# A change to a kernel

A Trainium2 kernel in raw Bass. Each change is traced through the code before it is run; then its result is given, and at the end why.

## The inputs

From the reference program:

~~~python
D_MODEL = 1024
BATCH = 1
SEQ = 512
DEPTH = 1
CTX_LEN = 256
GRID_W = 64
N_MOD = 6
POOL_WINDOWS = (2, 4, 8, 16)
N_POOL_GROUPS = len(POOL_WINDOWS)
POOL_GROUP_DIM = D_MODEL // 8
D_POOL = N_POOL_GROUPS * POOL_GROUP_DIM
HEAD_DIM = 64
N_HEADS = D_MODEL // HEAD_DIM
D_RWKV = N_HEADS * HEAD_DIM
N_DIR = 2
LORA_W = 64
LORA_A = 64
LORA_G = 128
SHORT_CONV = 3
D_CONV = 3 * D_RWKV + N_DIR * LORA_W + N_DIR * LORA_A + LORA_G
N_BRANCHES = 2
D_IN = D_POOL + D_CONV + N_BRANCHES * D_MODEL
GN_EPS = 64e-5
RMS_EPS = 1e-6
DECAY_OFFSET = 0.5
N_GROUPS = 4
EXPERTS_PER_GROUP = 8
N_EXPERTS = N_GROUPS * EXPERTS_PER_GROUP
TOP_K = 2
D_EXPERT = D_MODEL // 4
kernel_name = 'hybrid_pool_rwkv7_hmoe_dit'
_drawn_inputs = setup_inputs
def setup_inputs(seed: int = 0) -> dict:
    key = jax.random.key(seed)
    ks = iter(jax.random.split(key, 40))
    L = DEPTH
    def nrm(shape, scale):
        return jax.random.normal(next(ks), shape, jnp.float32) * scale
    conv_base = jnp.array([0.25, 0.5, 0.25], jnp.float32)[None, :, None]
    return {
        'x': nrm((BATCH, SEQ, D_MODEL), 1.0),
        'c': nrm((BATCH, D_MODEL), 1.0),
        'ctx': nrm((BATCH, CTX_LEN, D_MODEL), 1.0),
        'c_ctx': nrm((D_MODEL,), 1.0),
        'ada_w': nrm((L, D_MODEL, N_MOD * D_MODEL), 0.5 * D_MODEL ** -0.5),
        'ada_b': nrm((L, N_MOD * D_MODEL), 0.02),
        'norm_gains': 1.0 + nrm((L, 4, D_MODEL), 0.05),
        'w_in': nrm((L, D_MODEL, D_IN), D_MODEL ** -0.5),
        'conv_w': conv_base + nrm((L, SHORT_CONV, D_CONV), 0.05),
        'pool_w': nrm((L, N_POOL_GROUPS, POOL_GROUP_DIM, POOL_GROUP_DIM), POOL_GROUP_DIM ** -0.5),
        'pool_scale': 1.0 + nrm((L, D_POOL), 0.05),
        'pool_proj': nrm((L, D_POOL, D_MODEL), D_POOL ** -0.5),
        'w0': jax.random.uniform(next(ks), (L, N_DIR, D_RWKV), jnp.float32, -6.0, 0.0),
        'w2': nrm((L, N_DIR, LORA_W, D_RWKV), 0.1),
        'a0': nrm((L, N_DIR, D_RWKV), 0.5),
        'a2': nrm((L, N_DIR, LORA_A, D_RWKV), 0.1),
        'g2': nrm((L, LORA_G, D_RWKV), LORA_G ** -0.5),
        'k_k': 0.85 + nrm((L, D_RWKV), 0.05),
        'k_a': 1.0 + nrm((L, D_RWKV), 0.05),
        'r_k': nrm((L, N_HEADS, HEAD_DIM), 0.1),
        'lnx_w': 1.0 + nrm((L, D_RWKV), 0.05),
        'lnx_b': nrm((L, D_RWKV), 0.02),
        'rwkv_proj': nrm((L, D_RWKV, D_MODEL), D_RWKV ** -0.5),
        'w_out': nrm((L, D_MODEL, D_MODEL), D_MODEL ** -0.5),
        'router_group_w': nrm((L, D_MODEL, N_GROUPS), D_MODEL ** -0.5),
        'router_group_b': nrm((L, N_GROUPS), 0.01),
        'router_expert_w': nrm((L, D_MODEL, N_EXPERTS), D_MODEL ** -0.5),
        'router_expert_b': nrm((L, N_EXPERTS), 0.01),
        'expert_w_gate': nrm((L, N_EXPERTS, D_MODEL, D_EXPERT), D_MODEL ** -0.5),
        'expert_w_up': nrm((L, N_EXPERTS, D_MODEL, D_EXPERT), D_MODEL ** -0.5),
        'expert_w_down': nrm((L, N_EXPERTS, D_EXPERT, D_MODEL), D_EXPERT ** -0.5),
    }
def setup_inputs(seed=0):
    import zlib
    import numpy as np
    out = dict(_drawn_inputs(seed))
    spreads = {}
    factors = {'lnx_b': 3.52}
    for name, (base, spread) in spreads.items():
        noise = np.random.default_rng([zlib.crc32(name.encode()), seed]).standard_normal(out[name].shape)
        drawn = base * np.exp(spread * noise) if base else spread * noise
        out[name] = __import__('jax').numpy.asarray(drawn.astype(out[name].dtype))
    for name, factor in factors.items():
        out[name] = (out[name] * factor).astype(out[name].dtype)
    return out
~~~

## The kernel

This version passes the check below. Parts that the changes do not touch are left out, as marked.

~~~python
from contextlib import ExitStack
import concourse.bass as bass
import numpy as np
from concourse import mybir
F32 = mybir.dt.float32
U32 = mybir.dt.uint32
I32 = mybir.dt.int32
ALU = mybir.AluOpType
ACT = mybir.ActivationFunctionType
AX = mybir.AxisListType
ds = bass.ds
P = 128
D = 1024
KT = D // P
SEQ, CTX = 512, 256
TOK = CTX + SEQ
HD = 64
C = 64
CTX_CHUNKS, LAT_CHUNKS = CTX // C, SEQ // C
# ... lines 20 to 22 left out
NG, EPG, NE = 4, 8, 32
FE = 256
# ... lines 25 to 60 left out
class Order:
    def __init__(self, sem, names):
        self.sem, self.names = sem, names
        self.at = {n: k + 1 + len(names) for k, n in enumerate(names)}
        self.next = 0
    def start(self, engine):
        engine.sem_inc(self.sem, len(self.names))
    def done(self, name, ins):
        assert self.names[self.next % len(self.names)] == name, (name, self.names[self.next % len(self.names)])
        self.next += 1
        ins.then_inc(self.sem, 1)
    def value(self, name, i=0, back=0):
        return i * len(self.names) + (self.at[name] - back * len(self.names))
def modulation(nc, g, I):
    with ExitStack() as ctx:
        sb = lambda n, s, d=F32: ctx.enter_context(nc.sbuf_tensor(n, s, d))
        sem = lambda n: ctx.enter_context(nc.semaphore(n))
        cvec = sb("cvec", [P, 2, KT])
        sig = sb("csig", [P, 2, KT])
# ... lines 80 to 87 left out
        ps = [ctx.enter_context(nc.psum_tensor(f"mod_ps{k}", [P, 512], F32)) for k in range(2)]
        pt = [ctx.enter_context(nc.psum_tensor(f"mod_pt{k}", [P, 4, P], F32)) for k in range(4)]
        small, wload, silu_ready, lhs_ready = sem("small"), [sem("wload0"), sem("wload1")], sem("silu"), sem("lhs")
        block_done, evac, turned, rest_out, mod_ready = sem("block_done"), sem("evac"), sem("turned"), [sem("ro0"), sem("ro1")], sem("mod_ready")
# ... lines 92 to 94 left out
            def _(sp):
                sp.dma_start(cvec[:, :, :], I["cvecs"]).then_inc(small, 16)
                sp.dma_start(bias[:, :], I["ada_b"]).then_inc(small, 16)
                sp.dma_start(g["masks"][:, :, :], I["masks"]).then_inc(small, 16)
                sp.dma_start(g["chan"][:, :], I["chan"]).then_inc(small, 16)
                with sp.Fori(0, ADA_N // 2) as i:
                    for u in range(2):
                        at = sp.snap(i * 2 * P * KT * 512 + u * P * KT * 512)
                        sp.wait_ge(block_done, i * 2)
                        sp.dma_start(w[:, u, :, :], flat(I["ada_w"], at, P * KT * 512).rearrange("(p k n) -> p k n", p=P, k=KT)).then_inc(wload[u], 16)
            @block.scalar
            def _(act):
                act.wait_ge(small, 64)
                act.activation(sig[:, :, :], cvec[:, :, :], ACT.Sigmoid).then_inc(silu_ready, 1)
# ... lines 109 to 157 left out
            def _(pool):
                with pool.Fori(0, (ADA_N - NF) // 2) as i:
                    for u in range(2):
                        blk = pool.snap(i * 1024 + u * 512)
                        pool.wait_ge(evac, i * 2 + NF + u + 1)
                        pool.dma_start(g["mod_rows"][:, ds(blk, 512)], rest[:, u, :]).then_inc(rest_out[u], 16)
                for u in range(2):
                    pool.wait_ge(rest_out[u], (ADA_N - NF) // 2 * 16)
def norm_and_turn(nc, g, I):
    with ExitStack() as ctx:
        sb = lambda n, s, d=F32: ctx.enter_context(nc.sbuf_tensor(n, s, d))
        sem = lambda n: ctx.enter_context(nc.semaphore(n))
# ... lines 170 to 177 left out
        summed, root, normed, turned, evac = sem("summed"), sem("root"), sem("normed"), sem("x_turned"), sem("x_evac")
        meaned = sem("meaned")
        with nc.Block() as block:
            @block.sync
            def _(sp):
                for t in range(NT):
                    src = I["ctx"][t * P:t * P + P, :] if t < CTX // P else I["x"][(t - 2) * P:(t - 1) * P, :]
                    sp.dma_start(xs[:, t, :], src).then_inc(loaded[t], 16)
            @block.scalar
            def _(act):
                for t in range(NT):
                    act.wait_ge(loaded[t], 16)
                    act.activation(sq[:, :], xs[:, t, :], ACT.Square, accum_out=st[:, 0, t:t + 1])
                    act.drain().then_inc(summed, 1)
                act.wait_ge(meaned, 1)
                act.activation(st[:, 2, :], st[:, 1, :], ACT.Sqrt).then_inc(root, 1)
            @block.vector
            def _(dve):
# ... lines 196 to 200 left out
                for t in range(NT + 1):
# ... lines 202 to 205 left out
                    if t >= 1:
                        s = t - 1
                        which = 1 if s < CTX // P else 0
                        scale = g["mod"][:, KT:2 * KT, which:which + 1].to_broadcast([P, KT, P])
# ... lines 210 to 213 left out
                        dve.tensor_tensor(g["hT"][:, :, s * P:s * P + P], tmp[:, :, :], shift, ALU.add)
                        dve.drain()
            @block.tensor
            def _(pe):
                for t in range(NT):
                    pe.wait_ge(normed, t + 1)
                    if t >= 2:
                        pe.wait_ge(evac, t - 1)
                    for k in range(KT):
                        last = pe.transpose(pt[t % 2][:, k, :], xn[:, t % 2, k * P:k * P + P], g["ident"])
                    last.then_inc(turned, 1)
def low_rank_inputs(nc, g, I):
    with ExitStack() as ctx:
        sb = lambda n, s, d=F32: ctx.enter_context(nc.sbuf_tensor(n, s, d))
        sem = lambda n: ctx.enter_context(nc.semaphore(n))
        w = sb("lr_w", [P, 3, KT, P])
        y = sb("lr_y", [P, 3, TOK])
        ps = [[ctx.enter_context(nc.psum_tensor(f"lr_ps{j}{k}", [P, 512], F32)) for k in range(2)] for j in range(3)]
        wl, mm, cv = sem("lr_loaded"), sem("lr_mm"), sem("lr_conv")
        hT, xw, xa, xg, chan = g["hT"], g["xw"], g["xa"], g["xg"], g["chan"]
        with nc.Block() as block:
            @block.sync
            def _(sp):
                sp.dma_start(w[:, :, :, :], I["w_lr"]).then_inc(wl, 16)
            @block.tensor
            def _(pe):
                pe.wait_ge(wl, 16)
                for j in range(3):
                    for part, (a, n) in enumerate(((CTX, SEQ), (0, CTX))):
                        if j == 2 and part == 1:
                            continue
                        for k in range(KT):
                            last = pe.matmul(ps[j][part][:, 0:n], w[:, j, k, :], hT[:, k, a:a + n], start=(k == 0), stop=(k == KT - 1))
                    last.then_inc(mm, 1)
# ... lines 248 to 270 left out
            def _(act):
                act.wait_ge(cv, 1)
                for d in range(2):
                    h = slice(64 * d, 64 * d + 64)
                    act.activation(xw[h, d, :], y[h, 0, :], ACT.Tanh)
                act.wait_ge(cv, 3)
                act.activation(xg[:, :], y[:, 2, CTX:TOK], ACT.Sigmoid)
def prepare(nc, g, I):
    with ExitStack() as ctx:
        sb = lambda n, s, d=F32: ctx.enter_context(nc.sbuf_tensor(n, s, d))
        sem = lambda n: ctx.enter_context(nc.semaphore(n))
# ... lines 282 to 302 left out
        pe_s, act_s, dve_s, pool_s = sem("pr_pe"), sem("pr_act"), sem("pr_dve"), sem("pr_pool")
        stored = [sem("pr_st0"), sem("pr_st1")]
        vstored = sem("pr_vst")
        hT, heads = g["hT"], g["mask"]("heads")
        pe_o = Order(pe_s, ["k", "r", "v", "a0", "a1", "w0", "w1", "norm", "bonus"])
        act_o = Order(act_s, ["tap_k", "tap_r", "ksq", "tap_v", "sig_a0", "sig_a1", "sig_w0", "sig_w1", "exp0", "rnorm", "exp1"])
        dve_o = Order(dve_s, ["conv_k", "kraw", "conv_r", "conv_v", "kds", "cum0", "cum1", "guard", "kk", "dec0", "dec1", "bonus"])
        pool_o = Order(pool_s, ["kd0", "kd1"])
# ... lines 311 to 316 left out
        with nc.Block() as block:
# ... lines 318 to 430 left out
            def _(pool):
                pool_o.start(pool)
                with pool.Fori(0, KT // 2) as i:
                    for u in range(2):
                        m = i * 2 + u
                        pool.wait_ge(dve_s, dve_o.value("kraw", m))
                        for d in range(2):
                            pool.wait_ge(act_s, act_o.value(f"sig_a{d}", m))
                            pool.tensor_tensor(kd[:, d, :], rate[:, d, :], k_ka[:, :], ALU.mult)
                            pool.drain()
                            pool_o.done(f"kd{d}", pool.tensor_tensor(kd[:, d, :], kd[:, d, :], k_rest[:, :], ALU.add))
            @block.vector
            def _(dve):
# ... lines 444 to 450 left out
                with dve.Fori(0, KT // 2) as i:
                    for u in range(2):
# ... lines 453 to 457 left out
                        for name in ("k", "r", "v"):
                            _j, y, b, bc, q = mixed[name]
                            dve.wait_ge(act_s, act_o.value(f"tap_{name}", m))
                            todo = [(b, CTX, SEQ)] + ([(bc, 0, CTX)] if bc is not None else [])
                            for tap in (0, 2):
                                for s, a, n in todo:
                                    dst = y[:, a + 1:a + n] if tap == 0 else y[:, a:a + n - 1]
                                    src = s[:, 0:n - 1] if tap == 0 else s[:, 1:n]
# ... lines 466 to 475 left out
                        dve.wait_ge(pool_s, pool_o.value("kd1", m))
# ... lines 477 to 479 left out
                        for d in range(2):
                            f = slice(None, None, 1 if d == 0 else -1)
                            rs = reset[:, d, :, :].rearrange("p c t -> p (c t)")
                            dve.wait_ge(act_s, act_o.value(f"sig_w{d}", m))
# ... lines 484 to 486 left out
                        dve.wait_ge(pe_s, pe_o.value("norm", m))
# ... lines 488 to 490 left out
                        dve.wait_ge(act_s, act_o.value("rnorm", m))
                        dve_o.done("kk", dve.tensor_tensor(kk[:, :], kraw[:, :], rnorm[:, :], ALU.mult))
                        for d in range(2):
# ... lines 494 to 496 left out
                            dve.wait_ge(act_s, act_o.value(f"exp{d}", m))
                            dve.wait_ge(stored[d], (m + 1) * 32)
# ... lines 499 to 503 left out
                            dve_o.done(f"dec{d}", dve.tensor_tensor(BK[:, d, :, 1, :], chunks(kd[:, d, :]), chunks(e_out[:, :]), ALU.mult))
                        dve.wait_ge(pe_s, pe_o.value("bonus", m))
                        dve_o.done("bonus", dve.tensor_tensor(g["bonus"][:, ds(mreg, 1), :], B_BONUS[:, :].unsqueeze(1), v[:, lat].unsqueeze(1), ALU.mult))
def recurrence(nc, g, part, S):
    n = (CTX_CHUNKS, LAT_CHUNKS)[part]
    first = (0, CTX_CHUNKS)[part]
    with_y = part == 1
    H = KT // 2
    with ExitStack() as ctx:
        sb = lambda nm, s, d=F32: ctx.enter_context(nc.sbuf_tensor(f"{nm}_{part}", s, d))
        sem = lambda nm: ctx.enter_context(nc.semaphore(f"{nm}_{part}"))
# ... lines 515 to 530 stand in the diff
            stages += [f"G{b}", f"X{b}", f"Tt{b}"]
        stages += ["G32", "X32", "X", "U"] + ["Y"] * with_y + ["S"]
# ... lines 533 to 540 stand in the diff
            return bank[4 * d + 2 * (stages.index(stage) % 2) + h]
        with nc.Block() as block:
            @block.sync
            def _(sp):
                NO, NV, NY = P * 2 * C, P * C, P * KT * C
                for d in range(2):
                    if with_y:
                        sp.sem_inc(y_stored[d], 16)
                sp.wait_ge(cleared, 1)
# ... lines 550 to 571 left out
                with sp.Fori(0, n - 1) as i:
# ... lines 573 to 576 left out
                    turned = [sp.snap(pe_o.value(f"Vt.1@{d}", i)) for d in range(2)]
# ... lines 578 to 581 left out
                    for d in range(2):
                        sp.wait_ge(pe_s, turned[d])
                        load(d, early, loaded_early[d], at_o[d], at_v[d])
                    for d in range(2):
                        sp.wait_ge(pe_s, used[d])
                        load(d, late, loaded_late[d], at_o[d], at_v[d])
                    if with_y:
                        for d in range(2):
                            sp.wait_ge(dve_s, y_ready[d])
                            store(d, at_y[d])
                if with_y:
                    for d in range(2):
                        sp.wait_ge(dve_s, dve_o.value(f"Y.1@{d}", n - 1))
# ... lines 595 to 598 left out
            def _(pe):
                pe_o.start(pe)
                pe.wait_ge(cleared, 1)
                with pe.Fori(0, n) as i:
                    I_ = g["ident"]
                    def free(stage, d, h):
# ... lines 605 to 608 left out
                        pe.wait_ge(o.sem, o.value(f"{old}.{h}@{d}", i, back))
                    def products(stage, d, h, terms):
                        out = ps(stage, d, h)
                        for q in range(H):
                            p = H * h + q
                            for j, (lhs, rhs) in enumerate(terms):
                                last = pe.matmul(out[:, q, :], lhs(p), rhs(p), start=(j == 0), stop=(j == len(terms) - 1))
                        pe_o.done(f"{stage}.{h}@{d}", last)
                    def turns(stage, d, h, src):
                        out = ps(stage, d, h)
                        for q in range(H):
                            last = pe.transpose(out[:, q, :], src[:, H * h + q, :], I_)
                        pe_o.done(f"{stage}.{h}@{d}", last)
                    def on_act(name, d, h):
                        pe.wait_ge(act_s, act_o.value(f"{name}.{h}@{d}", i))
# ... lines 624 to 629 stand in the diff
                            if stage == "B" and h == 0:
                                pe.wait_ge(loaded_early[d], (i + 1) * 16 * (1 + 2 * len(early)))
                            free(stage, d, h)
                            products(stage, d, h, [(m(bd[d][stage]), lambda p: KR[d][:, p, :, :].rearrange("p b t -> p (b t)"))])
                    for stage, x in (("Bt", "B"), ("Kt", "Kh"), ("Vt", "V")):
                        for d, h in dh:
                            free(stage, d, h)
                            turns(stage, d, h, bd[d][x])
                    for d, h in dh:
                        free("T1", d, h)
                        on_dve("Tt1", d, h)
                        turns("T1", d, h, W[d]["Tt"])
                    for b in (*LEVELS, 32):
                        for d, h in dh:
                            free(f"G{b}", d, h)
                            if b == 2:
# ... lines 646 to 652 stand in the diff
                            if b > 2:
                                on_act(f"Tt{b // 2}", d, h)
                            lhs, rhs = ("Tt", "G") if b < 32 else ("G", "Tt")
                            products(f"X{b}", d, h, [(m(W[d][lhs]), m(W[d][rhs]))])
                        if b < 32:
                            for d, h in dh:
                                free(f"Tt{b}", d, h)
                                on_dve(f"X{b}", d, h)
                                turns(f"Tt{b}", d, h, W[d]["T"])
                    for d, h in dh:
                        if h == 0:
                            pe.wait_ge(loaded_late[d], (i + 1) * 16 * 2 * len(late))
                        pe.wait_ge(dve_s, dve_o.value(f"S.{h}@{d}", i, 1))
# ... lines 666 to 671 left out
                    if with_y:
                        for d, h in dh:
                            free("Y", d, h)
                            on_act("U", d, h)
                            products("Y", d, h, [(m(S[d]), m(bd[d]["R"])), (m(W[d]["U"]), m(W[d]["Arb"])), (m(W[d]["Vt"]), m(W[d]["Ark"]))])
                    for d, h in dh:
                        free("S", d, h)
                        on_act("U", d, h)
                        products("S", d, h, [(m(W[d]["Bt"]), m(W[d]["U"])), (m(W[d]["Kt"]), m(W[d]["Vt"]))])
            @block.scalar
# ... lines 682 to 687 stand in the diff
                                act.wait_ge(pe_s, pe_o.value(f"{stage}.{h}@{d}", i))
                                act_o.done(f"{stage}.{h}@{d}", act.activation(half(W[d][dst], h), ps(stage, d, h)[:, :, :], ACT.Copy, scale=scale))
# ... lines 690 to 700 stand in the diff
                for d in range(2):
                    for x in early + late:
                        dve.memset(bd[d][x][:, :, :], 0.0)
                dve.drain().then_inc(cleared, 1)
                mask = lambda nm: g["mask"](nm).unsqueeze(1).to_broadcast([P, H, P])
                wide = lambda nm: g["mask"](nm).rearrange("p (a t) -> p a t", a=2).unsqueeze(1).to_broadcast([P, H, 2, C])
                spread = lambda x: x.unsqueeze(2).to_broadcast([P, H, 2, C])
                four = lambda x: x.rearrange("p h (a t) -> p h a t", a=2)
                dh = [(d, h) for d in range(2) for h in range(2)]
                with dve.Fori(0, n) as i:
                    dve.drain()
                    for d in range(2):
                        chunk = dve.snap(i + first) if d == 0 else dve.snap(i * -1 + (first + n - 1))
                        dve.tensor_copy(PC[:, d, :], g["decay_end"][:, d, ds(chunk, 1), :].rearrange("p a i -> p (a i)"))
# ... lines 715 to 734 stand in the diff
                            dve.sem_inc(x_seen, 1)
                            mk = mask(f"{sets[d][3]}{b}" if b < 32 else sets[d][4]).bitcast(U32)
                            dve_o.done(f"X{b}.{h}@{d}", dve.copy_predicated(half(W[d]["T" if b < 32 else "Tt"], h), mk, src[:, :, :]))
                    if with_y:
                        for d, h in dh:
                            if h == 0:
                                dve.wait_ge(y_stored[d], (i + 1) * 16)
                            src = product("Y", d, h)
                            for hh in range(2):
                                q = slice(64 * hh, 64 * hh + 64)
                                last = dve.tensor_copy(yc[d][q, H * h:H * h + H, :], src[q, :, q])
                            dve_o.done(f"Y.{h}@{d}", last)
                    for d, h in dh:
                        src = product("S", d, h)
# ... lines 749 to 751 left out
def read_out(nc, g, I, ry):
    with ExitStack() as ctx:
        sb = lambda n, s, d=F32: ctx.enter_context(nc.sbuf_tensor(n, s, d))
        sem = lambda n: ctx.enter_context(nc.semaphore(n))
# ... lines 756 to 766 left out
        with nc.Block() as block:
            @block.sync
            def _(sp):
                sp.dma_start(g2[:, :], I["g2"]).then_inc(loaded, 16)
                for k in range(KT):
                    for d in range(2):
                        src = g["y_chunks"][d:d + 1, :].rearrange("a (c p i t) -> (a p) i c t", c=LAT_CHUNKS, p=P, i=KT)
                        sp.dma_start(y[:, d, k, :].rearrange("p (c t) -> p c t", t=C), src[:, k, :, :]).then_inc(y_loaded[k // (KT // 2)], 16)
# ... lines 775 to 796 left out
            def _(act):
                for j in range(N + 2):
# ... lines 799 to 803 left out
                    if j >= 2:
# ... lines 805 to 810 left out
                        act.activation(rs[:, t % 2, :], rs[:, t % 2, :], ACT.Exp, scale=-0.5).then_inc(rs_s, 1)
# ... lines 812 to 835 left out
def pooling(nc, g, I, py):
    NT = SEQ // P
    with ExitStack() as ctx:
        sb = lambda n, s, d=F32: ctx.enter_context(nc.sbuf_tensor(n, s, d))
        sem = lambda n: ctx.enter_context(nc.semaphore(n))
# ... lines 841 to 844 left out
        ps = [ctx.enter_context(nc.psum_tensor(f"pl_ps{k}", [P, SEQ], F32)) for k in range(8)]
# ... lines 846 to 849 left out
            def _(sp):
                sp.dma_start(w[:, :, :], I["w_pool"]).then_inc(loaded, 16)
                sp.dma_start(pw[:, :, :], I["pool_w"]).then_inc(loaded, 16)
                for j in range(4):
                    if j >= 2:
                        sp.wait_ge(d_ps, j - 1)
                    sp.dma_start(box[:, j % 2, :, :], I["pool_box"][j]).then_inc(boxed[j % 2], 16)
# ... lines 857 to 872 left out
            def _(dve):
                for t in range(NT):
                    dve.wait_ge(u_ps, t + 1)
                    dve.tensor_copy(u[:, t, :], ps[t][:, :]).then_inc(u_sb, 1)
                for j in range(4):
                    dve.wait_ge(d_ps, j + 1)
                    if j >= 2:
                        dve.wait_ge(y_ps, j - 1)
                    dve.tensor_copy(diff[:, j % 2, :], ps[4 + j % 2][:, :]).then_inc(d_sb, 1)
            @block.scalar
            def _(act):
                for j in range(4):
                    act.wait_ge(y_ps, j + 1)
                    act.activation(py[:, j, :], ps[j][:, :], ACT.Copy, scale=g["chan"][:, 41 + j:42 + j])
MG = 2 * KT + 4 + KT
def merge(nc, g, I, py, ry, merged):
    with ExitStack() as ctx:
        sb = lambda n, s, d=F32: ctx.enter_context(nc.sbuf_tensor(n, s, d))
        sem = lambda n: ctx.enter_context(nc.semaphore(n))
        w = sb("mg_w", [P, 2, MG, P])
        sig = sb("mg_sig", [P, 2, 2, SEQ])
        ps = [[ctx.enter_context(nc.psum_tensor(f"mg_ps{u}{k}", [P, SEQ], F32)) for k in range(4)] for u in range(2)]
        loaded = [sem("mg_loaded0"), sem("mg_loaded1")]
        pe_s, act_s, dve_s = sem("mg_pe"), sem("mg_act"), sem("mg_dve")
        pe_o = Order(pe_s, ["gp", "gr", "pp", "rp"])
        act_o = Order(act_s, ["gp", "gr"])
        dve_o = Order(dve_s, ["pp", "rp", "out"])
        hT = g["hT"]
# ... lines 901 to 903 left out
            def _(sp):
                for u in range(2):
                    sp.dma_start(w[:, u, :, :], I["w_merge"][u].rearrange("p (m n) -> p m n", m=MG)).then_inc(loaded[u], 16)
                with sp.Fori(0, KT // 2 - 1) as i:
                    for u in range(2):
                        at = sp.snap(i * 2 * NW + (u + 2) * NW)
                        sp.wait_ge(pe_s, i * 8 + 4 * u + 4)
                        sp.dma_start(w[:, u, :, :], flat(I["w_merge"], at, NW).rearrange("(p m n) -> p m n", p=P, m=MG)).then_inc(loaded[u], 16)
# ... lines 912 to 924 left out
            def _(act):
                with act.Fori(0, KT // 2) as i:
                    for u in range(2):
                        m = i * 2 + u
                        for k, name in enumerate(("gp", "gr")):
                            act.wait_ge(pe_s, m * 4 + k + 1)
                            if k == 0:
                                act.wait_ge(dve_s, i * 6)
                            act_o.done(name, act.activation(sig[:, u, k, :], ps[u][k][:, :], ACT.Sigmoid))
# ... lines 934 to 945 left out
def project_out(nc, g, I, merged, x1, logits):
    NT = SEQ // P
    with ExitStack() as ctx:
        sb = lambda n, s, d=F32: ctx.enter_context(nc.sbuf_tensor(n, s, d))
        sem = lambda n: ctx.enter_context(nc.semaphore(n))
# ... lines 951 to 958 left out
        ps = [ctx.enter_context(nc.psum_tensor(f"po_ps{k}", [P, D], F32)) for k in range(2)]
# ... lines 960 to 967 left out
        with nc.Block() as block:
# ... lines 969 to 984 left out
            def _(pe):
                pe.wait_ge(loaded, 96)
                def product(t):
                    if t >= 2:
                        pe.wait_ge(dve_x, t - 1)
                    for h in range(2):
                        for k in range(KT):
                            last = pe.matmul(ps[t % 2][:, h * 512:h * 512 + 512], merged[:, k, t * P:t * P + P], w[:, k, h * 512:h * 512 + 512], start=(k == 0), stop=(k == KT - 1))
                    last.then_inc(pe_m, 1)
# ... lines 994 to 1062 left out
def route(nc, g, logits, R):
    NT = SEQ // P
    with ExitStack() as ctx:
        sb = lambda n, s, d=F32: ctx.enter_context(nc.sbuf_tensor(n, s, d))
        sem = lambda n: ctx.enter_context(nc.semaphore(n))
# ... lines 1068 to 1072 left out
        sel, te, oh1, oh2, msk = t8("rt_sel"), t8("rt_te"), t8("rt_oh1"), t8("rt_oh2"), t8("rt_msk")
# ... lines 1074 to 1076 left out
        base, cnt, over, tmpc, incl = (sb(f"rt_c{j}", [P, NE]) for j in range(5))
# ... lines 1078 to 1082 left out
        ps = ctx.enter_context(nc.psum_tensor("rt_ps", [P, NT + 1, NE], F32))
        pt = ctx.enter_context(nc.psum_tensor("rt_pt", [P, TILES], F32))
        ex, ex_done, cst, both_ready, pref = sem("rt_exp_in"), sem("rt_exp"), sem("rt_cst"), sem("rt_both"), sem("rt_prefix")
        zeroed, slots_ready, scattered, tab, turned = sem("rt_zeroed"), sem("rt_slots"), sem("rt_scattered"), sem("rt_tab"), sem("rt_turned")
        rows_cleared = sem("rt_rows_cleared")
        X = AX.X
        with nc.Block() as block:
            @block.sync
            def _(sp):
                sp.wait_ge(cst, 1)
                for q in range(SPILL):
                    sp.dma_start(g["y_dram"][(NE + q) * SLOTS:(NE + q + 1) * SLOTS, :], zero_rows[:, :]).then_inc(rows_cleared, 16)
                sp.wait_ge(rows_cleared, SPILL * 16)
# ... lines 1096 to 1114 left out
            def _(act):
                act.wait_ge(ex, 1)
                act.activation(eg[:, :, :], tg[:, :, :], ACT.Exp).then_inc(ex_done, 1)
                act.wait_ge(ex, 2)
                act.activation(e2[:, :, :], mb[:, :, :], ACT.Exp).then_inc(ex_done, 1)
            @block.tensor
            def _(pe):
                pe.wait_ge(both_ready, 1)
                for t in range(NT + 1):
                    for q in range(t):
                        last = pe.matmul(ps[:, t, :], g["mask"]("ones"), both[:, q, :], start=(q == 0), stop=(t == NT and q == t - 1))
                    if t < NT:
                        last = pe.matmul(ps[:, t, :], g["mask"]("before"), both[:, t, :], start=(t == 0), stop=True)
                last.then_inc(pref, 1)
                pe.wait_ge(tab, 16)
                pe.transpose(pt[:, :], table[:, :], g["ident"][0:TILES, 0:TILES]).then_inc(turned, 1)
            @block.vector
            def _(dve):
                def tt(o, a, b, op):
# ... lines 1134 to 1153 left out
                for q in range(4):
                    src = el[:, :, 8 * q:8 * q + 8]
# ... lines 1156 to 1213 left out
                dve.wait_ge(turned, 1)
                dve.tensor_copy(R["tok"][:, :], pt[:, :])
def experts(nc, g, I, R):
    with ExitStack() as ctx:
        sb = lambda n, s, d=F32: ctx.enter_context(nc.sbuf_tensor(n, s, d))
        sem = lambda n: ctx.enter_context(nc.semaphore(n))
        w = sb("ex_w", [P, 2, EXPERT_W])
        idx = sb("ex_idx", [P, 2, 1], U32)
        xe = sb("ex_x", [P, 2, D])
        xT = sb("ex_xT", [P, 2, KT, P])
        sg = sb("ex_sig", [P, 2, FE])
        h = sb("ex_h", [P, 2, FE])
        hT = sb("ex_hT", [P, 2, 2, P])
        y = sb("ex_y", [P, 2, D])
        p_x = ctx.enter_context(nc.psum_tensor("ex_px", [P, KT, P], F32))
        p_gu = [ctx.enter_context(nc.psum_tensor(f"ex_pgu{u}", [P, 2 * FE], F32)) for u in range(2)]
        p_h = [ctx.enter_context(nc.psum_tensor(f"ex_ph{u}", [P, 2, P], F32)) for u in range(2)]
        p_y = ctx.enter_context(nc.psum_tensor("ex_py", [P, D], F32))
        NWE = P * EXPERT_W
        gu = lambda u: w[:, u, 0:KT * 2 * FE].rearrange("p (k n) -> p k n", k=KT)
        dn = lambda u: w[:, u, KT * 2 * FE:].rearrange("p (k n) -> p k n", k=2)
        def run(tag, pairs, spill):
            wl, gath, yst = [sem(f"{tag}_w{u}") for u in range(2)], [sem(f"{tag}_g{u}") for u in range(2)], [sem(f"{tag}_y{u}") for u in range(2)]
            s = {n: sem(f"{tag}_{n}") for n in ("turned", "xT", "gu", "sig", "h", "hturned", "hT", "down", "y", "idx", "seen", "seen2", "stored")}
            U = 1 if spill else 2
            with nc.Block() as block:
                def loop(eng, body):
                    if not spill:
                        with eng.Fori(0, pairs) as i:
                            for u in range(2):
                                body(i, u, i * 2 + u)
                    else:
                        count = eng.value_load(R["spill_tiles"][0:1, 0:1], min_val=0, max_val=SPILL)
                        with eng.Fori(0, SPILL) as i:
# ... lines 1248 to 1250 left out
                def _(sp):
                    def body(i, u, t):
                        if spill:
# ... lines 1254 to 1256 left out
                            sp.wait_ge(s["down"], i)
                        else:
                            at = sp.snap(i * 2 * NWE + u * NWE)
                            at_y = sp.snap(i * 2 * SLOTS * D + u * SLOTS * D)
                            sp.wait_ge(s["down"], i * 2 + u - 1 if u else i * 2)
# ... lines 1262 to 1265 left out
                        sp.dma_start(flat(g["y_dram"], at_y, SLOTS * D).rearrange("(p n) -> p n", p=P), y[:, u, :]).then_inc(yst[u], 16)
                    if spill:
                        def one(i, u, t):
                            at, at_y = body(i, u, t)
                            load(0, at)
                            sp.wait_ge(s["y"], i + 1)
                            store(0, at_y)
                            sp.wait_ge(yst[0], i * 16 + 16)
                            sp.sem_inc(s["stored"], 1)
                        loop(sp, one)
                    else:
                        for u in range(2):
                            load(u, u * NWE)
                        with sp.Fori(0, pairs - 1) as i:
                            for u in range(2):
                                at = sp.snap(i * 2 * NWE + (u + 2) * NWE)
                                at_y = sp.snap(i * 2 * SLOTS * D + u * SLOTS * D)
                                sp.wait_ge(s["down"], i * 2 + u + 1)
# ... lines 1284 to 1291 left out
                            sp.wait_ge(yst[u], pairs * 16)
                @block.gpsimd
                def _(pool):
                    def body(i, u, t):
                        tile = pool.snap(i + NE) if spill else pool.snap(i * 2 + u)
                        if spill:
                            pool.wait_ge(s["turned"], i)
                        else:
                            pool.wait_ge(s["turned"], i * 2)
                        pool.sem_inc(s["seen"], 1)
                        pool.tensor_copy(idx[:, u, :], R["tok"][:, ds(tile, 1)]).then_inc(s["idx"], 1)
                        pool.wait_ge(s["idx"], i * U + u + 1)
                        pool.sem_inc(s["seen2"], 1)
                        pool.indirect_dma_start(out=xe[:, u, :], out_offset=None, in_=g["f_dram"],
                                                in_offset=bass.IndirectOffsetOnAxis(ap=idx[:, u, 0:1], axis=0)).then_inc(gath[u], 16)
                    loop(pool, body)
                @block.tensor
                def _(pe):
                    def turn(i, u, t):
                        pe.wait_ge(gath[u], (i + 1) * 16)
                        pe.wait_ge(s["xT"], t)
                        for k in range(KT):
                            last = pe.transpose(p_x[:, k, :], xe[:, u, k * P:k * P + P], g["ident"])
                        last.then_inc(s["turned"], 1)
                    def tile(i, u, t, nxt):
                        pe.wait_ge(wl[u], (i + 1) * 16)
                        pe.wait_ge(s["xT"], t + 1)
# ... lines 1319 to 1324 left out
                        last.then_inc(s["gu"], 1)
# ... lines 1326 to 1330 left out
                        last.then_inc(s["hturned"], 1)
                        pe.wait_ge(s["hT"], t + 1)
# ... lines 1333 to 1336 left out
                        last.then_inc(s["down"], 1)
# ... lines 1338 to 1351 left out
                def _(act):
                    def body(i, u, t):
                        act.wait_ge(s["turned"], t + 1)
                        act.wait_ge(s["gu"], i if spill else i * 2)
                        act.activation(xT[:, u, :, :], p_x[:, :, :], ACT.Copy).then_inc(s["xT"], 1)
                        act.wait_ge(s["gu"], t + 1)
                        act.wait_ge(s["h"], i if spill else i * 2)
                        act.activation(sg[:, u, :], p_gu[u][:, 0:FE], ACT.Sigmoid).then_inc(s["sig"], 1)
                        act.wait_ge(s["down"], t + 1)
                        act.wait_ge(yst[u], i * 16)
                        act.activation(y[:, u, :], p_y[:, :], ACT.Copy).then_inc(s["y"], 1)
# ... lines 1363 to 1365 left out
                    def xt(i, u, t, guard):
                        act.wait_ge(s["turned"], t + 1)
                        if guard is not None:
                            act.wait_ge(s["gu"], guard)
                        act.activation(xT[:, u, :, :], p_x[:, :, :], ACT.Copy).then_inc(s["xT"], 1)
                    def rest(i, u, t, nxt):
                        act.wait_ge(s["gu"], t + 1)
                        act.wait_ge(s["h"], i * 2)
                        act.activation(sg[:, u, :], p_gu[u][:, 0:FE], ACT.Sigmoid).then_inc(s["sig"], 1)
                        if nxt is not None:
                            xt(*nxt)
                        act.wait_ge(s["down"], t + 1)
                        act.wait_ge(yst[u], i * 16)
                        act.activation(y[:, u, :], p_y[:, :], ACT.Copy).then_inc(s["y"], 1)
# ... lines 1380 to 1387 left out
                def _(dve):
                    def body(i, u, t):
                        dve.wait_ge(s["sig"], t + 1)
                        dve.wait_ge(s["hturned"], i if spill else i * 2)
# ... lines 1392 to 1394 left out
                        dve.wait_ge(s["hturned"], t + 1)
                        dve.wait_ge(s["down"], i if spill else i * 2)
                        dve.tensor_copy(hT[:, u, :, :], p_h[u][:, :, :]).then_inc(s["hT"], 1)
# ... lines 1398 to 1400 left out
def combine(nc, g, I, R, x1, out):
    NT = SEQ // P
    with ExitStack() as ctx:
        sb = lambda n, s, d=F32: ctx.enter_context(nc.sbuf_tensor(n, s, d))
        sem = lambda n: ctx.enter_context(nc.semaphore(n))
# ... lines 1406 to 1411 left out
        acc_s, sum_s, mean_s, root_s, out_s, stored = sem("cb_acc_s"), sem("cb_sum"), sem("cb_mean"), sem("cb_root"), sem("cb_out"), sem("cb_stored")
        with nc.Block() as block:
            @block.gpsimd
            def _(pool):
                for t in range(NT):
                    for j in range(2):
                        pool.indirect_dma_start(out=rows[:, t, j, :], out_offset=None, in_=g["y_dram"],
                                                in_offset=bass.IndirectOffsetOnAxis(ap=R["slot"][:, j, t:t + 1], axis=0)).then_inc(gath[t], 16)
            @block.sync
            def _(sp):
                sp.dma_start(gt[:, :], g["mod_rows"][:, 3 * D:4 * D]).then_inc(loaded, 16)
                sp.dma_start(gain[:, :], I["gains"][2:3, :].to_broadcast([P, D])).then_inc(loaded, 16)
                for t in range(NT):
                    sp.wait_ge(out_s, t + 1)
                    sp.dma_start(out[0, t * P:t * P + P, :], acc[:, t, :]).then_inc(stored, 16)
                sp.wait_ge(stored, NT * 16)
            @block.scalar
            def _(act):
                for t in range(NT):
                    act.wait_ge(acc_s, t + 1)
                    act.activation(sq[:, :], acc[:, t, :], ACT.Square, accum_out=st[:, t, 0:1])
                    act.drain().then_inc(sum_s, 1)
                    act.wait_ge(mean_s, t + 1)
                    act.activation(st[:, t, 2:3], st[:, t, 1:2], ACT.Sqrt).then_inc(root_s, 1)
            @block.vector
            def _(dve):
                dve.wait_ge(loaded, 32)
                dve.tensor_tensor(gt[:, :], gt[:, :], gain[:, :], ALU.mult)
                for t in range(NT):
# ... lines 1441 to 1443 left out
                    dve.scalar_tensor_tensor(out=acc[:, t, :], in0=rows[:, t, 1, :], scalar=R["gate"][:, 1, t:t + 1], in1=rows[:, t, 0, :], op0=ALU.mult, op1=ALU.add).then_inc(acc_s, 1)
                for t in range(NT):
                    dve.wait_ge(sum_s, t + 1)
                    dve.tensor_scalar(st[:, t, 1:2], st[:, t, 0:1], 1.0 / D, RMS_EPS, ALU.mult, ALU.add).then_inc(mean_s, 1)
# ... lines 1448 to 1452 left out
                    dve.tensor_tensor(acc[:, t, :], acc[:, t, :], x1[:, t, :], ALU.add).then_inc(out_s, 1)
def layout(a):
    a = {k: np.asarray(v) for k, v in a.items()}
    L = {k: (v[0] if k not in ("x", "ctx", "c", "c_ctx") else v) for k, v in a.items()}
# ... lines 1457 to 1493 left out
    gu = np.concatenate([L["expert_w_gate"], L["expert_w_up"]], 2).reshape(NE, KT, P, 2 * FE).transpose(0, 2, 1, 3).reshape(NE, P, -1)
    dn = L["expert_w_down"].reshape(NE, 2, P, D).transpose(0, 2, 1, 3).reshape(NE, P, -1)
    out["w_experts"] = np.concatenate([gu, dn], 2)
    return {k: np.ascontiguousarray(v) for k, v in out.items()}
def program(nc, I, out):
    with ExitStack() as ctx:
        sb = lambda n, s, d=F32: ctx.enter_context(nc.sbuf_tensor(n, s, d))
        dram = lambda n, s, d=F32: nc.dram_tensor(n, s, d, kind="Internal").ap()
        g = {"masks": sb("masks_sb", [P, NM, P]), "chan": sb("chan_sb", [P, 64]), "mod": sb("mod_cols", [P, 2 * KT, 2])}
        g["mask"] = lambda n: g["masks"][:, MASKS.index(n), :]
        g["ident"] = g["mask"]("ident")
        g["mod_rows"] = dram("mod_rows_dram", [P, 4 * D])
        g["y_chunks"] = dram("y_chunks", [2, LAT_CHUNKS * P * KT * C])
        g["v_dram"] = dram("v_chunks", [KT, CHUNKS * P * C])
        g["kr_dram"] = dram("kr_chunks", [2, KT, CHUNKS * P * 2 * C])
        g["bk_dram"] = dram("bk_chunks", [2, KT, CHUNKS * P * 2 * C])
        g["hT"] = sb("hT", [P, KT, TOK])
# ... lines 1511 to 1519 left out
        with ExitStack() as inner:
            g["xw"] = inner.enter_context(nc.sbuf_tensor("xw_sb", [P, 2, TOK], F32))
            g["xa"] = inner.enter_context(nc.sbuf_tensor("xa_sb", [P, 2, TOK], F32))
# ... lines 1523 to 1529 left out
        with ExitStack() as mixers:
            msb = lambda n, s: mixers.enter_context(nc.sbuf_tensor(n, s, F32))
            with ExitStack() as inner:
                S = [inner.enter_context(nc.sbuf_tensor(f"state{d}", [P, KT, P], F32)) for d in range(2)]
                with nc.Block() as block:
                    @block.vector
                    def _(dve):
                        for d in range(2):
                            dve.memset(S[d][:, :, :], 0.0)
                        dve.memset(g["small"][:, 0:1], GN_EPS)
                        dve.tensor_scalar(g["mean_w"], g["mask"]("heads"), 1.0 / HD, None, ALU.mult)
# ... lines 1541 to 1563 left out
~~~

## The check

Each version is built for the chip and then run in the instruction-level simulator with its race detector on. The run must end, and the outputs must be finite and agree with the reference within bounds. A version can fail by a data race, a semaphore race, a deadlock, NaN or inf, wrong values, a read of memory that it has not written, or a refusal by the build. The simulator fills memory that was never written with NaN and refuses most reads of bytes that still belong to an earlier tile. The race detector takes semaphore waits and drains, with what follows from them, as order. Queue order serves between TensorE's matmuls and transposes, except in the row-tile case below; on another engine it does not order a compute instruction's write after an earlier compute instruction's read, whatever the distance. It also counts as data races, when nothing orders them, two engines on one PSUM bank and 32-partition quadrant, reads included; two matmuls from different row tiles of one tiling mode into one bank and quadrant; and two Pool instructions in which different Q7 cores both read or both write the same 16 partitions, the cores being counted from each operand's start partition. A wait on an engine's compute instruction covers its earlier compute instructions. Most reads of SBUF or PSUM bytes last written under another tensor's name are refused, padding included.

## Change 1, to the kernel above

~~~diff
--- before.py
+++ after.py
@@ -515,16 +515,16 @@
         KR = [sb(f"rc_KR{d}", [P, KT, 2, C]) for d in range(2)]
         early, late = ["B", "Kh", "V"], ["K"] + ["R"] * with_y
         bd = [{x: sb(f"rc_{x}bd{d}", [P, KT, P]) for x in early + late} for d in range(2)]
-        mats = ["M", "Aak", "Bt", "Kt", "Vt", "T", "Tt", "G"] + ["Arb", "Ark"] * with_y
+        mats = ["U", "Aak", "Bt", "Kt", "Vt", "T", "Tt", "G"] + ["Arb", "Ark"] * with_y
         W = [{x: sb(f"rc_{x}{d}", [P, KT, P]) for x in mats} for d in range(2)]
-        for w in W:
-            w["U"] = w["M"]
+        M = [sb(f"rc_M{d}", [P, KT, C]) for d in range(2)]
         PC = sb("rc_PC", [P, 2, KT])
         yc = [sb(f"rc_y{d}", [P, KT, C]) for d in range(2)] if with_y else None
         bank = [ctx.enter_context(nc.psum_tensor(f"rc_ps{j}_{part}", [P, H, P], F32)) for j in range(8)]
         loaded_early, loaded_late = [sem("rc_early0"), sem("rc_early1")], [sem("rc_late0"), sem("rc_late1")]
         pe_s, act_s, dve_s = sem("rc_pe"), sem("rc_act"), sem("rc_dve")
         cleared, x_seen = sem("rc_cleared"), sem("rc_x_seen")
+        pool_seen = sem("rc_pool_seen")
         y_stored = [sem("rc_y_stored0"), sem("rc_y_stored1")]
         stages = ["B", "Kh", "Bt", "Kt", "Vt", "T1"]
         for b in LEVELS:
@@ -533,8 +533,10 @@
         by_act = {"Bt", "Kt", "Vt", "T1", "X", "U"} | {f"G{b}" for b in (*LEVELS, 32)} | {f"Tt{b}" for b in LEVELS}
         halves = lambda names: [f"{s}.{h}@{d}" for s in names for d in range(2) for h in range(2)]
         pe_o = Order(pe_s, halves(stages))
-        act_o = Order(act_s, halves([s for s in stages if s in by_act]))
-        dve_o = Order(dve_s, halves(["B", "Kh", "Tt1"] + [s for s in stages[6:] if s not in by_act]))
+        act_o = Order(act_s, halves(["M"] + [s for s in stages if s in by_act]))
+        pool_s = sem("rc_pool")
+        pool_o = Order(pool_s, [f"I.{d}" for d in range(2)])
+        dve_o = Order(dve_s, halves(["B", "Tt1", "Kh"] + [s for s in stages[6:] if s not in by_act]))
         sets = [("strict_up", "incl_up", "up1", "low", "up32"), ("strict_low", "incl_low", "low1", "up", "low32")]
         half = lambda x, h: x[:, H * h:H * h + H, :]
         def ps(stage, d, h):
@@ -624,6 +626,7 @@
                     def on_dve(name, d, h):
                         pe.wait_ge(dve_s, dve_o.value(f"{name}.{h}@{d}", i))
                     m = lambda x: (lambda p: x[:, p, :])
+                    twice = lambda x: (lambda p: x[:, p:p + 1, :].to_broadcast([P, 2, C]))
                     dh = [(d, h) for d in range(2) for h in range(2)]
                     for stage in ("B", "Kh"):
                         for d, h in dh:
@@ -646,7 +649,7 @@
                                 on_act("T1", d, h)
                             else:
                                 on_dve(f"X{b // 2}", d, h)
-                            products(f"G{b}", d, h, [(m(W[d]["M"]), m(W[d]["T"]))])
+                            products(f"G{b}", d, h, [(twice(M[d]), m(W[d]["T"]))])
                         for d, h in dh:
                             free(f"X{b}", d, h)
                             on_act(f"G{b}", d, h)
@@ -682,6 +685,10 @@
             def _(act):
                 act_o.start(act)
                 with act.Fori(0, n) as i:
+                    for d in range(2):
+                        for h in range(2):
+                            act.wait_ge(pe_s, pe_o.value(f"B.{h}@{d}", i))
+                            act_o.done(f"M.{h}@{d}", act.activation(half(M[d], h), ps("B", d, h)[:, :, 0:C], ACT.Copy, scale=-1.0))
                     def copy(stage, dst, scale=1.0):
                         for d in range(2):
                             for h in range(2):
@@ -690,11 +697,19 @@
                     for stage, dst in (("Bt", "Bt"), ("Kt", "Kt"), ("Vt", "Vt"), ("T1", "T")):
                         copy(stage, dst)
                     for b in (*LEVELS, 32):
-                        copy(f"G{b}", "G", -1.0)
+                        copy(f"G{b}", "G")
                         if b < 32:
                             copy(f"Tt{b}", "Tt")
                     copy("X", "G")
                     copy("U", "U", -1.0)
+            @block.gpsimd
+            def _(pool):
+                pool_o.start(pool)
+                with pool.Fori(0, n) as i:
+                    for d in range(2):
+                        pool.wait_ge(pe_s, pe_o.value(f"U.1@{d}", i, 1))
+                        pool.sem_inc(pool_seen, 1)
+                        pool_o.done(f"I.{d}", pool.tensor_copy(W[d]["Tt"][:, :, :], g["ident"].unsqueeze(1).to_broadcast([P, KT, P])))
             @block.vector
             def _(dve):
                 dve_o.start(dve)
@@ -715,20 +730,23 @@
                     def product(stage, d, h):
                         dve.wait_ge(pe_s, pe_o.value(f"{stage}.{h}@{d}", i))
                         return ps(stage, d, h)
-                    for stage, first_m, second_m in (("B", "M", "Arb"), ("Kh", "Aak", "Ark")):
-                        for d, h in dh:
-                            strict, incl = sets[d][:2]
-                            src = product(stage, d, h)
-                            last = dve.tensor_tensor(four(half(W[d][first_m], h)), spread(src[:, :, 0:C]), wide(strict), ALU.mult)
-                            if with_y:
-                                last = dve.tensor_tensor(four(half(W[d][second_m], h)), spread(src[:, :, C:P]), wide(incl), ALU.mult)
-                            dve_o.done(f"{stage}.{h}@{d}", last)
-                    dve.drain()
+                    def expand(dst, src, msk, d, h):
+                        return dve.tensor_tensor(four(half(W[d][dst], h)), spread(src), wide(msk), ALU.mult)
                     for d, h in dh:
-                        tt = half(W[d]["Tt"], h)
-                        dve.tensor_tensor(tt, half(W[d]["M"], h), mask(sets[d][2]), ALU.mult)
-                        dve.drain()
-                        dve_o.done(f"Tt1.{h}@{d}", dve.scalar_tensor_tensor(out=tt, in0=tt, scalar=-1.0, in1=mask("ident"), op0=ALU.mult, op1=ALU.add))
+                        src = product("B", d, h)
+                        dve.wait_ge(act_s, act_o.value(f"M.{h}@{d}", i))
+                        dve_o.done(f"B.{h}@{d}", expand("Arb", src[:, :, C:P], sets[d][1], d, h) if with_y else dve.engine_nop())
+                    for d, h in dh:
+                        dve.wait_ge(pool_s, pool_o.value(f"I.{d}", i))
+                        dve.sem_inc(x_seen, 1)
+                        mk = mask(sets[d][2]).bitcast(U32).rearrange("p h (a t) -> p h a t", a=2)
+                        dve_o.done(f"Tt1.{h}@{d}", dve.copy_predicated(four(half(W[d]["Tt"], h)), mk, spread(half(M[d], h))))
+                    for d, h in dh:
+                        src = product("Kh", d, h)
+                        last = expand("Aak", src[:, :, 0:C], sets[d][0], d, h)
+                        if with_y:
+                            last = expand("Ark", src[:, :, C:P], sets[d][1], d, h)
+                        dve_o.done(f"Kh.{h}@{d}", last)
                     for b in (*LEVELS, 32):
                         for d, h in dh:
                             src = product(f"X{b}", d, h)
~~~

### Trace

1. The hunks, in order.
   - Allocation: `mats` swaps "M" for "U", the alias `w["U"] = w["M"]` goes, `M` becomes compact `[P, KT, C]` per direction, and `pool_seen` is new.
   - Orders: `act_o` gains "M" at the front, `pool_o` has `I.0`, `I.1`, and `dve_o` becomes B, Tt1, Kh.
   - PE: `twice` broadcasts M to `[P, 2, C]`, and the G products use it as the stationary operand.
   - ACT: copies `ps("B")[:, :, 0:C]` into M with scale -1, and the G copy loses its -1.
   - Pool: writes ident into `W[d]["Tt"]` each trip.
   - DVE: B writes only Arb, or a nop. Tt1 is a predicated copy. Kh moves after Tt1. Two drains go.

2. Do the assertions in `Order.done` hold? `halves` yields (d,h) = 00, 01, 10, 11 per stage. ACT's M loops nest d then h, and Bt, Kt, Vt, T1 follow. DVE runs B, Tt1, Kh, each over `dh`, matching the new list. Pool does I.0 and I.1. The body is traced with whole trips, so the sequence wraps cleanly.

3. Can the pool wait be met on the first trip? Let N be the length of `pe_o`. `value(U.1@d, 0, 1)` is k+1+N-N = k+1, at most N, and `pe_o.start` adds N, so trip 0 passes. Trip 1 needs k+1+N, which is met when U.1@d of trip 0 completes. DVE on trip 0 waits `pool_o.value("I.0", 0)` = 3 and I.1 = 4. `start` gives 2, so each wait needs its own copy. On trip n-1 it waits 2(n-1)+3, reached by the pool's copy of that trip. Nothing is short.

4. Is there a cycle? PE does B, Kh, then Bt behind DVE B, if `free` takes the stage two back (lines 605 to 608 are left out; the bank choice `stages.index(stage) % 2` fits that). DVE B needs PE B and ACT M, and ACT M needs only PE B. DVE Tt1 needs the pool, which needs PE U of the previous trip. DVE Kh needs PE Kh, already issued without DVE's Tt1 of this trip. PE Kt needs DVE Kh, and T1 needs Tt1. Every edge points backwards, so there is no deadlock, also in part 0.

5. Bank of stage B is now read by ACT and DVE. Do they collide? In part 1 DVE executes `dve.wait_ge(act_s, act_o.value(f"M.{h}@{d}", i))` before reading columns C:P of the same bank, so the reads are ordered. The next PE writer is Bt. B is not in `by_act`, so its release is DVE's B increment, which follows the ACT wait. In part 0 DVE reads nothing, but `dve.engine_nop()` sits behind that wait and reaches the engine, so its increment stands for ACT's read too.

6. M's hazards. ACT overwrites M after PE B.h@d of trip i. PE's G32 of trip i-1 precedes B in PE order, and the Trainium skill's TensorE page says matmuls start and complete in program order. DVE's read of M in Tt1 of trip i-1 preceded PE's T1 through `on_dve("Tt1", d, h)`, so it too is behind. Forward: G2 waits `on_act("T1", d, h)`, after all four M copies on ACT. Later levels are behind that. DVE's Tt1 reads M after the four waits in its B loop. No unordered pair.

7. Tt's hazards. The pool writes all KT blocks after U.1@d of the previous trip. After that point PE's printed stages Y and S read Bt, Kt, Vt, U, Arb, Ark, S and R, not Tt. Lines 666 to 671, left out, hold the X and U products, which come at or before that increment in order. DVE's X32 write and ACT's Tt copies were awaited by PE before U. DVE's Tt1 waits for I.d. The drain removed between the old in-place pair goes with that pair. In the Tt1 step only one DVE instruction writes Tt now, and no DVE instruction reads back another's result there.

8. Pool against Pool: both copies span partitions 0 to 127 from start 0, so core k reads and writes 16k to 16k+15 each time. Both operands are in SBUF, and the pool never touches PSUM. No core clash.

9. Is Tt right after the predicated copy? Old: -(B·mask) on `up1` or `low1`, plus ident. New: ident, replaced on that mask by `spread(M)`, with M = -B. The off-diagonal mask excludes the ones, provided `up1` names positions inside the strict triangle, as the old product with the strict mask requires for a unit triangular inverse. Mask, destination and source are all `[P, H, 2, C]`, the mask's bitcast has the same four-byte width, and the source broadcasts with step 0.

10. M is now unmasked: does the diagonal, the wrong triangle or the other head leak? G[(a,t), j] = Σ M[l,t]·T[l,j]. T has only j's b-block, so l is in j's block and head. X[i,j] = Σ Tt[k,i]·G[k,j] takes k in i's block. For d = 0 the mask `low{b}` keeps i's block above j's, so M[l,k] has l below k: strictly upper, as before. At b = 32, X32[i,j] = Σ G[k,i]·Tt[k,j] under `up32` has l in i's block and k in j's, upper again. For d = 1 the triangles swap. Cross-head garbage in G meets exact zeros of Tt or is masked out.

11. Could the garbage be infinite, making 0·inf? The decays are set in omitted code. With a log decay of about e^-0.5 at most per step, 64 steps reach about e^39, near 1e17, far inside fp32. The old code already multiplied these same PSUM values by mask zeros, so an infinity would have made NaN there too. The sign works out once: -1 in M, none in G.

12. Is the `[P, 2, C]` stationary operand legal? Partition is dim 0, later steps are 0 and 1 elements, and there are 128 columns, matching the 128 output partitions. The Trainium skill gives an operand start address and step/count pairs, and it names no refusal of a zero step in weights. fp32 takes no fast weight load. This remains a builder risk.

13. U, Arb, Aak, Ark. U is wholly written by ACT's U copy before Y and S read it, and its next write follows PE U of the next trip, after those reads. Aak and Ark wait for PE Kh, which follows the last trip's X and Y. Forward, PE Kt's release and X32's wait cover DVE's Kh. Omitted lines naming `W[d]["M"]` cannot be judged. The printed ones have none.

14. Space: W keeps its count, and M adds 2 × 2048 = 4096 B per partition. Part 1 of the recurrence holds 8192 + 40960 + 81920 + 4096 + 64 + 4096 = 139328 B. The outer total cannot be formed from the printed lines, but hT at 24576 and the states at 8192 leave room before masks and bonus. Two semaphores per part are few.

15. Weighing: no printed pair is unordered, no wait is unreachable and the algebra holds. The riskiest new access is the pool's write of Tt, closed by `pool.wait_ge(pe_s, pe_o.value(f"U.1@{d}", i, 1))` with DVE's wait on I.d. The remaining doubt is a builder refusal of a broadcast operand, or of space. The forecast is a pass.

Verdict before the run: it passes the check (chance of passing: 82 in 100).

### Result

The version was refused by the build.

~~~text
AssertionError: matmul: the stationary operand (lhsT) lowers to [[512, 128], [0, 2], [1, 64]], which must be a [K, M] pattern with exactly one free dimension (got 3 dims including the partition dim); slice or rearrange lhsT so its free dims merge (the compiler back end: "RHS AP can only have one free dimension")
  line 1559, in program: recurrence(nc, g, 0, S)
  line 600, in recurrence: @block.tensor
  line 652, in _: products(f"G{b}", d, h, [(twice(M[d]), m(W[d]["T"]))])
  line 617, in products: last = pe.matmul(out[:, q, :], lhs(p), rhs(p), start=(j == 0), stop=(j == len(terms) - 1))
~~~

## Trying a fix

Step 12 of the trace named this doubt. In the message, 512 is M's partition step of KT * C, and [0, 2], [1, 64] are the two free dimensions of `twice(M[d])`, whose zero step cannot merge. The stationary operand needs 128 stored columns; `W[d]["M"]` supplies them, with U on T, dead by then.

~~~diff
--- before.py
+++ after.py
@@ -516,7 +516,8 @@
         early, late = ["B", "Kh", "V"], ["K"] + ["R"] * with_y
         bd = [{x: sb(f"rc_{x}bd{d}", [P, KT, P]) for x in early + late} for d in range(2)]
-        mats = ["U", "Aak", "Bt", "Kt", "Vt", "T", "Tt", "G"] + ["Arb", "Ark"] * with_y
+        mats = ["M", "Aak", "Bt", "Kt", "Vt", "T", "Tt", "G"] + ["Arb", "Ark"] * with_y
         W = [{x: sb(f"rc_{x}{d}", [P, KT, P]) for x in mats} for d in range(2)]
-        M = [sb(f"rc_M{d}", [P, KT, C]) for d in range(2)]
+        for w in W:
+            w["U"] = w["T"]
         PC = sb("rc_PC", [P, 2, KT])
         yc = [sb(f"rc_y{d}", [P, KT, C]) for d in range(2)] if with_y else None
@@ -627,5 +628,4 @@
                         pe.wait_ge(dve_s, dve_o.value(f"{name}.{h}@{d}", i))
                     m = lambda x: (lambda p: x[:, p, :])
-                    twice = lambda x: (lambda p: x[:, p:p + 1, :].to_broadcast([P, 2, C]))
                     dh = [(d, h) for d in range(2) for h in range(2)]
                     for stage in ("B", "Kh"):
@@ -650,5 +650,5 @@
                             else:
                                 on_dve(f"X{b // 2}", d, h)
-                            products(f"G{b}", d, h, [(twice(M[d]), m(W[d]["T"]))])
+                            products(f"G{b}", d, h, [(m(W[d]["M"]), m(W[d]["T"]))])
                         for d, h in dh:
                             free(f"X{b}", d, h)
@@ -689,5 +689,7 @@
                         for h in range(2):
                             act.wait_ge(pe_s, pe_o.value(f"B.{h}@{d}", i))
-                            act_o.done(f"M.{h}@{d}", act.activation(half(M[d], h), ps("B", d, h)[:, :, 0:C], ACT.Copy, scale=-1.0))
+                            dst = half(W[d]["M"], h).rearrange("p h (a t) -> p h a t", a=2)
+                            src = ps("B", d, h)[:, :, 0:C].unsqueeze(2).to_broadcast([P, H, 2, C])
+                            act_o.done(f"M.{h}@{d}", act.activation(dst, src, ACT.Copy, scale=-1.0))
                     def copy(stage, dst, scale=1.0):
                         for d in range(2):
@@ -740,6 +742,6 @@
                         dve.wait_ge(pool_s, pool_o.value(f"I.{d}", i))
                         dve.sem_inc(x_seen, 1)
-                        mk = mask(sets[d][2]).bitcast(U32).rearrange("p h (a t) -> p h a t", a=2)
-                        dve_o.done(f"Tt1.{h}@{d}", dve.copy_predicated(four(half(W[d]["Tt"], h)), mk, spread(half(M[d], h))))
+                        mk = mask(sets[d][2]).bitcast(U32)
+                        dve_o.done(f"Tt1.{h}@{d}", dve.copy_predicated(half(W[d]["Tt"], h), mk, half(W[d]["M"], h)))
                     for d, h in dh:
                         src = product("Kh", d, h)
~~~

The stationary slice now has one free dimension of 128. The ten W tensors per direction match the old count, so part 1 returns to 135232 B. T's last printed readers, G32 and the Tt16 turns, precede PE's U; T is rewritten only after PE's next T1, behind Y and S. Remaining risks are ACT's broadcast read, `engine_nop` in part 0, and left-out lines reading T. These leave a pass likely. Chance of passing: 80 in 100.

The patched version read memory that it had not written, or went out of bounds.

~~~text
RuntimeError: Attempt to read data for sbuf tensor cb_acc (id: 197) accessed memory that's potentially conflicting with
  - ex_w (line 1238, 
~~~

### A second try, on top of the first

The first fault is gone: the stationary operand built, and the run went through `recurrence` to `combine`. There ACT's Square takes `acc` behind `acc_s`; `cb_acc` reuses bytes of `ex_w`, and the printed code always writes `acc` before `acc_s` rises. Bytes still `ex_w`'s mean that the read came too early. Recounted, the G and Tt1 algebra and T's reuse leave no printed pair open. What reaches a later phase is the semaphore count: `pool_seen` and `rc_pool` take two new ones in each of two parts. Likely this moves later names onto used semaphores whose values remain, so that a wait passes at once. One repair is to return to the old eleven per part: `pool_s` takes the place of `x_seen`, and the unawaited increments go to `cleared`, ordered after its counted increment.

~~~diff
--- before.py
+++ after.py
@@ -525,6 +525,5 @@
         loaded_early, loaded_late = [sem("rc_early0"), sem("rc_early1")], [sem("rc_late0"), sem("rc_late1")]
         pe_s, act_s, dve_s = sem("rc_pe"), sem("rc_act"), sem("rc_dve")
-        cleared, x_seen = sem("rc_cleared"), sem("rc_x_seen")
-        pool_seen = sem("rc_pool_seen")
+        cleared, pool_s = sem("rc_cleared"), sem("rc_pool")
         y_stored = [sem("rc_y_stored0"), sem("rc_y_stored1")]
         stages = ["B", "Kh", "Bt", "Kt", "Vt", "T1"]
@@ -536,5 +535,4 @@
         pe_o = Order(pe_s, halves(stages))
         act_o = Order(act_s, halves(["M"] + [s for s in stages if s in by_act]))
-        pool_s = sem("rc_pool")
         pool_o = Order(pool_s, [f"I.{d}" for d in range(2)])
         dve_o = Order(dve_s, halves(["B", "Tt1", "Kh"] + [s for s in stages[6:] if s not in by_act]))
@@ -708,8 +706,9 @@
             def _(pool):
                 pool_o.start(pool)
+                pool.wait_ge(cleared, 1)
                 with pool.Fori(0, n) as i:
                     for d in range(2):
                         pool.wait_ge(pe_s, pe_o.value(f"U.1@{d}", i, 1))
-                        pool.sem_inc(pool_seen, 1)
+                        pool.sem_inc(cleared, 1)
                         pool_o.done(f"I.{d}", pool.tensor_copy(W[d]["Tt"][:, :, :], g["ident"].unsqueeze(1).to_broadcast([P, KT, P])))
             @block.vector
@@ -741,5 +740,5 @@
                     for d, h in dh:
                         dve.wait_ge(pool_s, pool_o.value(f"I.{d}", i))
-                        dve.sem_inc(x_seen, 1)
+                        dve.sem_inc(cleared, 1)
                         mk = mask(sets[d][2]).bitcast(U32)
                         dve_o.done(f"Tt1.{h}@{d}", dve.copy_predicated(half(W[d]["Tt"], h), mk, half(W[d]["M"], h)))
@@ -753,5 +752,5 @@
                         for d, h in dh:
                             src = product(f"X{b}", d, h)
-                            dve.sem_inc(x_seen, 1)
+                            dve.sem_inc(cleared, 1)
                             mk = mask(f"{sets[d][3]}{b}" if b < 32 else sets[d][4]).bitcast(U32)
                             dve_o.done(f"X{b}.{h}@{d}", dve.copy_predicated(half(W[d]["T" if b < 32 else "Tt"], h), mk, src[:, :, :]))
~~~

Each part again takes eleven semaphores, so `combine` gets what it had in the passing version. Pool first waits for `cleared`, and DVE's loop increments follow PE's and SP's waits on it, so no early count can arise. The reading rests on how semaphores are handed out, which no printed line shows. If instead the cause lies elsewhere, the message will return. Chance of passing: 55 in 100.

The patched version passed the check.

The check confirms the full-width `W[d]["M"]` and a version with eleven semaphores per part; it was not run on a chip. The first try cures the refusal and gives up compact `M`. The second went in as one patch with `pool.wait_ge(cleared, 1)`, so the count is not proven as the cure. Carried-over values remain a guess.

## Why change 1 failed

Outside `perf_mode=DoubleRow`, the builder allows a matmul's stationary operand exactly one free dimension, counted after the free dims that can merge have merged. This rule comes from the message; the Trainium skill's SBUF page gives the general operand form of start address and step/count pairs. Before the change, `m(W[d]["M"])` met the rule, because each row of `M` stored all 128 columns next to each other.

The refusal hid a second fault, which showed in `combine`, a phase that neither the change nor the first patch edits. What the runs bear out is limited. With `pool_seen` and `rc_pool` added to the old names, the run failed there. With `pool_s` in the place of `x_seen`, the unawaited marks moved to `cleared`, and Pool waiting on `cleared` first, it passed.

The count is the likely link, since names made later draw on the same semaphores of a NeuronCore. A semaphore taken over by a later phase has to start from zero, or a wait for a count can pass before the event it stands for. How these are handed out and cleared is in no printed line.

On a chip. The build refuses this version, so no program exists and nothing reaches a chip.

The trace in hindsight. Step 12 went wrong. It asked the right question, then reasoned: "Partition is dim 0, later steps are 0 and 1 elements, and there are 128 columns". It counted columns and took the general operand form as covering a stationary operand. It rested on finding "no refusal of a zero step in weights", which is the absence of a rule, though it did end by calling this a builder risk.

The printed code gave a hint. KR's two blocks, a moving operand, are flattened with `rearrange("p b t -> p (b t)")` before the matmul, and every other stationary operand that the printed lines of `recurrence` pass to `products` is an `m(...)` view.

Step 15 kept a "broadcast operand" refusal as a doubt but ranked it below a pass.

Step 14 closed the other question too early. "Two semaphores per part are few" gives a number per part and no total, although `recurrence` is built for two parts and other phases follow. The runs do not prove that the count was the second fault, but the step had nothing with which to rule it out. Its space sum of 139328 B holds, and so do the pool waits of 3 and 4 in step 3.

To carry over. When a change feeds a broadcast or compacted view to a matmul as its stationary operand, write out the lowered step/count pairs and check that the free dims merge into exactly one. A zero-step outer dim of count 2 over 64 unit-step elements does not merge. When a change adds semaphores, total them over the whole program, and treat a failure in an untouched later phase as a reason to look at shared resources.
